# A change to a kernel

A Trainium2 kernel in Tile. Each change is traced through the code before it is run; then its result is given, and at the end why.

## The inputs

From the reference program:

~~~python
D_MODEL = 2048
BATCH = 1
SEQ = 128
DEPTH = 1
DEC_BATCH = 1
DEC_SEQ = 512
PAST_LEN = 128
GRID_W = 64
MLA_HEADS = 8
QK_NOPE = 128
QK_ROPE = 64
V_HEAD = 128
Q_LORA = 512
KV_LORA = 256
MLA_WIDTH = MLA_HEADS * V_HEAD
ROPE_AXIS_FREQS = QK_ROPE // 4
ROPE_THETA = 10000.0
Q_BLOCK = 128
RWKV_HEADS = 16
RWKV_HEAD = 64
RWKV_WIDTH = RWKV_HEADS * RWKV_HEAD
DECAY_LORA = 64
ICLR_LORA = 64
GATE_LORA = 128
MIX_WIDTH = MLA_WIDTH + RWKV_WIDTH
OFF_KV = Q_LORA
OFF_KR = OFF_KV + KV_LORA
OFF_RW = OFF_KR + QK_ROPE
RW_COLS = 3 * RWKV_WIDTH + DECAY_LORA + ICLR_LORA + GATE_LORA
IN_COLS = OFF_RW + RW_COLS
D_FF = ((8 * D_MODEL + 3 * 256 - 1) // (3 * 256)) * 256
LN_EPS = 1e-5
RMS_EPS = 1e-6
GN_EPS = 64e-5
ALPHA = (2.0 * DEPTH) ** 0.25
BETA = (8.0 * DEPTH) ** -0.25
kernel_name = "hymba_mla_rwkv7_flow_step"
F32 = jnp.float32
~~~

The reference program's inputs, by name, type and shape:

~~~text
x_prompt: float32 [1, 128, 2048]
x_sample: float32 [1, 512, 2048]
cache_ckv: float32 [1, 1, 128, 256]
cache_krope: float32 [1, 1, 128, 64]
state_wkv_fwd: float32 [1, 1, 16, 64, 64]
state_wkv_bwd: float32 [1, 1, 16, 64, 64]
c: float32 [1, 2048]
c_ctx: float32 [2048]
w_mod: float32 [1, 2048, 12288]
b_mod: float32 [1, 12288]
w_in: float32 [1, 2048, 4160]
q_norm_g: float32 [1, 512]
kv_norm_g: float32 [1, 256]
w_uq: float32 [1, 512, 1536]
w_uk: float32 [1, 256, 1024]
w_uv: float32 [1, 256, 1024]
tok_shift_mu: float32 [1, 3328]
w0_fwd: float32 [1, 1024]
w_up_fwd: float32 [1, 64, 1024]
a0_fwd: float32 [1, 1024]
a_up_fwd: float32 [1, 64, 1024]
w0_bwd: float32 [1, 1024]
w_up_bwd: float32 [1, 64, 1024]
a0_bwd: float32 [1, 1024]
a_up_bwd: float32 [1, 64, 1024]
g_up: float32 [1, 128, 1024]
k_k: float32 [1, 1024]
k_a: float32 [1, 1024]
r_k: float32 [1, 1024]
gn_g: float32 [1, 1024]
gn_b: float32 [1, 1024]
w_out: float32 [1, 2048, 2048]
ln1_g: float32 [1, 2048]
ln1_b: float32 [1, 2048]
w_ffn_gate: float32 [1, 2048, 5632]
w_ffn_up: float32 [1, 2048, 5632]
w_ffn_down: float32 [1, 5632, 2048]
ln2_g: float32 [1, 2048]
ln2_b: float32 [1, 2048]
~~~

## The kernel

This version passes the check below. Parts that the changes do not touch are left out, as marked.

~~~python
import math
from contextlib import ExitStack
import concourse.bass as bass
import concourse.tile as tile
from concourse import mybir
from concourse._compat import with_exitstack
F32 = mybir.dt.float32
F32R = mybir.dt.float32r
AF = mybir.ActivationFunctionType
ALU = mybir.AluOpType
AX = mybir.AxisListType
PSUM = bass.MemoryType.PSUM
P = 128
NS = 512
NP = 128
NT = NS + NP
HN = NT // 2
NK = NT + NP
HK = NK // 2
D = 2048
KT = D // P
# ... lines 22 to 32 left out
VEC = {}
_off = 0
for _n, _w in (("bmod", 192), ("qg", 4), ("kvg", 2), ("mu", 26), ("w0", 16), ("a0", 16), ("kk", 8), ("ka", 8),
               ("rk", 8), ("gng", 8), ("gnb", 8), ("ln1g", 16), ("ln1b", 16), ("ln2g", 16), ("ln2b", 16)):
    VEC[_n] = (_off, _w)
    _off += _w
NV = _off
CST = {}
_off = 0
for _n, _w in (("ident", 128), ("gmask", 128), ("lmask", 32), ("par", 2), ("blk", 128), ("cen", 128), ("blk2", 2), ("sel", 2),
               ("ones", 1), ("rst", 384), ("rot", 128)):
    CST[_n] = (_off, _w)
    _off += _w
NC_ = _off
N_S = 12
N_E = 3
N_W = 6
N_RAW = 3
GROUPS = ((0, 2), (2, 2), (4, 4), (8, 4), (12, 4))
N_PART = 3
TURN = 0.5
W_HOP = 2.4
M_HOP = 4.9
FIRST = (8.0, 7.0, 6.0)
RANK_R = 0
RANK_S = 1
RANK_W = 2
RANK_A = 3
RANK_Q = 3
RANK_M = 4
HOPS = ({"load": 3.73, "pow": 3.84, "kk": 1.18, "dec": 1.25, "prep": 1.68, "vr": 2.17, "tv": 0.36, "bk": 0.36, "gram": 1.35,
         "inv": 12.0, "d32": 1.2, "d32b": 1.92, "d64": 1.44, "d64b": 1.44, "x": 0.48, "s": 0.85, "p": 0.72,
         "bon0": 0.92, "bon": 0.36, "cen0": 0.0, "cen": 0.36, "ysq": 0.28, "pow2": 3.84, "gup0": 0.0, "gup": 0.36,
         "wm": 5.98, "ev": 1.0, "sq": 3.77},
        {"load": 3.69, "pow": 2.76, "kk": 0.42, "dec": 1.0, "prep": 3.6, "vr": 1.2, "tv": 0.85, "bk": 0.54, "gram": 1.35,
         "inv": 14.0, "d32": 1.51, "d32b": 1.96, "d64": 1.3, "d64b": 1.44, "x": 0.61, "s": 0.85, "p": 0.72,
         "bon0": 0.94, "bon": 0.36, "cen0": 0.0, "cen": 0.51, "ysq": 0.71, "pow2": 3.84, "gup0": 0.0, "gup": 0.36,
         "rms": 2.33, "krs": 7.15, "rope": 0.6, "sc": 0.0, "turn": 0.0, "val": 0.0})
N_WS = 2
# ... lines 72 to 78 stand in the diff
NORM1 = "V"
# ... lines 80 to 85 stand in the diff
N_BOTH = 3
NORM3 = "V"
class Tensor:
    def __init__(self, eng):
        self.eng, self.now = eng, 0.0
    def matmul(self, out, lhsT, rhs, start, stop, share=1.0):
        n = 1
        for s in rhs.shape[1:]:
            n *= s
        k, m = lhsT.shape[0], lhsT.shape[-1]
        if rhs.dtype == F32R and n >= 256:
            t = n
        else:
            t = 4 * max(n, 16) * (0.25 if m <= 32 and n > 64 else 0.7 if m <= 32 else 0.8 if m <= 64 else 1.0)
        self.now += share * t / 2400.0
        self.eng.matmul(out, lhsT, rhs, start=start, stop=stop)
    def transpose(self, out, x, ident):
        self.now += 0.11
        self.eng.transpose(out, x, ident)
class Job:
    def __init__(self, gen, rank):
        self.gen, self.rank, self.ready, self.done, self.result = gen, rank, 0.0, False, None
class Jobs:
    def __init__(self, pe):
        self.pe, self.live = pe, []
    def spawn(self, gen, rank):
        job = Job(gen, rank)
        job.ready = self.pe.now
        self.live.append(job)
        return job
    def step(self):
        free = [j for j in self.live if not isinstance(j.ready, Job) or j.ready.done]
        for j in free:
            if isinstance(j.ready, Job):
                j.ready = self.pe.now
        now = max(self.pe.now, min(j.ready for j in free))
        job = min((j for j in free if j.ready <= now), key=lambda j: j.rank)
        self.pe.now = now
        try:
# ... lines 125 to 133 left out
def step_kernel(ctx: ExitStack, tc: tile.TileContext, a: dict, o: dict, upto: int = 99, npairs: int = NPAIR, dbg=None):
    nc = tc.nc
    HOP = dict(HOPS[0])
    V, A, G, DMA = nc.vector, nc.scalar, nc.gpsimd, nc.sync
    T = Tensor(nc.tensor)
    cp = ctx.enter_context(tc.tile_pool(name="cp", bufs=1))
    sctx = ExitStack()
    sp = sctx.enter_context(tc.tile_pool(name="sp", bufs=1))
    acc_ps = sctx.enter_context(tc.tile_pool(name="accps", bufs=2, space=PSUM))
    m_ps = sctx.enter_context(tc.tile_pool(name="mps", bufs=3, space=PSUM))
    dram = ctx.enter_context(tc.tile_pool(name="dram", bufs=1, space=bass.MemoryType.DRAM))
    uid = [0]
    def nm(s):
        uid[0] += 1
        return f"{s}_{uid[0]}"
    def tile_(name, n, tag, bufs, dtype=F32):
        return sp.tile([P, n], dtype, tag=tag, name=nm(name), bufs=bufs)
    rctx = ExitStack()
    rp = rctx.enter_context(tc.tile_pool(name="rp", bufs=1))
    def rtile(name, n, tag, bufs, dtype=F32):
        return rp.tile([P, n], dtype, tag=tag, name=nm(name), bufs=bufs)
    def slot(name, dtype=F32):
# ... lines 156 to 166 left out
    def xps():
        return m_ps.tile([P, 512], F32, tag="x", name=nm("x"), bufs=1)
    vec = cp.tile([P, NV], F32, name="vec")
    DMA.dma_start(out=vec, in_=a["vecs"])
    cst = sp.tile([P, CST["rot"][0]], F32, name="cst")
    DMA.dma_start(out=cst, in_=a["consts"][:, :CST["rot"][0]])
    def vcol(name, i=0, n=1):
        return vec[:, VEC[name][0] + i: VEC[name][0] + i + n]
    def con(name):
        return cst[:, CST[name][0]: CST[name][0] + CST[name][1]]
    ident = con("ident")
    mhalf = cp.tile([P, 16], F32, name="mhalf")
    G.memset(mhalf, -0.5)
    def tt(eng, out, x, y, op):
        eng.tensor_tensor(out=out, in0=x, in1=y, op=op)
# ... lines 182 to 187 left out
        V.scalar_tensor_tensor(out=out, in0=x, scalar=s, in1=y, op0=op0, op1=op1)
    def act(out, x, f, bias=0.0, scale=1.0):
        A.activation(out, x, f, bias=bias, scale=scale)
# ... lines 191 to 200 left out
    def load_raw(src):
        raw = tile_("raw", 512, "raw", N_RAW)[:, :src.shape[-1]]
        DMA.dma_start(out=raw, in_=src)
        return raw
    def split_w(r):
# ... lines 206 to 209 left out
        tt(V, lo, r, hi.bitcast(F32), ALU.subtract)
        return hi, lo
    def split_x(x, mk, n=NT):
        hi, lo = mk("xh", F32R), mk("xl", F32R)
        A.copy(hi[:, :n], x)
        tt(V, lo[:, :n], x, hi[:, :n].bitcast(F32), ALU.subtract)
        return hi, lo
    def mm3(ps, w, cols, x, first, last):
        (wh, wl), (xh, xl) = w, x
        for i, (ww, xx) in enumerate(((wh, xh), (wh, xl), (wl, xh))):
# ... lines 220 to 227 left out
    class Weights:
        def __init__(self, srcs):
            self.srcs = iter(srcs)
            self.raw, self.ahead = None, None
            self.get()
            self.get()
        def get(self):
            w, self.ahead = self.ahead, None if self.raw is None else split_w(self.raw)
            src = next(self.srcs, None)
            self.raw = None if src is None else load_raw(src)
            return w
    def big(ps, ws, xs):
        for g in range(len(xs) // 4):
            yield from granule(ps, ws.get(), g, xs)
    def tiles(srcs, n, g0=0):
        return (src[g0 + g] for src in srcs for g in range(n))
    def run(gen):
        for _ in gen:
# ... lines 246 to 252 left out
    def wmod_first(n, c0, w):
        m = 1024 // w
        held = []
        for k in range(0, KT, m):
            raw = rtile("wm", 2 * NT, "w", N_W)[:, :1024].rearrange("p (k c) -> p k c", k=m)
            DMA.dma_start(out=raw, in_=a["w_mod"][n, k: k + m, :, c0: c0 + w].rearrange("k p c -> p k c"))
            held += [raw[:, j] for j in range(m)]
# ... lines 260 to 263 left out
    def wmod_ahead(n):
        for k in range(0, KT, 4):
            raw = hp.tile([P, 2048], F32, tag="wm4", name=nm("wm4"), bufs=1).rearrange("p (k c) -> p k c", k=4)
            DMA.dma_start(out=raw, in_=a["w_mod"][n, k: k + 4].rearrange("k p c -> p k c"))
            yield HOP["wm"]
            for j in range(4):
                yield raw[:, j]
    def wmod_chunk(n, raws, c0=0, w=512):
        ps = xps()
        kt = 0
        for raw in raws:
            if isinstance(raw, float):
                yield raw
                continue
            g = kt % 4
            T.matmul(ps[32 * g: 32 * g + 32, :w], cs[:, 2 * kt: 2 * kt + 32], raw, start=kt < 4, stop=kt >= 12)
            kt += 1
        ev = edge("ev")
        V.tensor_copy(ev[:, :w], ps[:, :w])
        yield HOP["ev"]
        p2 = xps()
        nb = w // P
        for b in range(nb):
            T.matmul(p2[:, 2 * b: 2 * b + 2], ev[:, b * P: b * P + P], con("sel"), start=True, stop=True)
# ... lines 288 to 304 left out
    hp = hctx.enter_context(tc.tile_pool(name="hp", bufs=1))
    ct = hp.tile([P, KT, 2], F32, name="ct")
    DMA.dma_start(out=ct, in_=a["cT"])
    cs = hp.tile([P, 2 * KT + 30], F32, name="cs")
    G.memset(cs, 0.0)
    ctt = hp.tile([P, KT, 2], F32, name="ctt")
    act(ctt, ct, AF.Tanh, scale=0.5)
    ts(V, ctt, ctt, 0.5, 0.5)
    tt(V, cs[:, :2 * KT], ctt.rearrange("p k c -> p (k c)"), ct.rearrange("p k c -> p (k c)"), ALU.mult)
    def hslot(name, dtype=F32):
        return hp.tile([P, NT], dtype, tag="hs", name=nm(name), bufs=32)
    rkv_d = [[dram.tile([P, NT], F32, name=f"rkv{i}{j}") for j in range(3)] for i in range(npairs)]
    att_d = [dram.tile([P, NT], F32, name=f"att{j}") for j in range(7)]
    mix_d = [dram.tile([P, NT], F32, name=f"mix{j}") for j in range(16)]
    def long(name):
        return rtile(name, 2 * NT, "w", N_W)
    def token_shift(p0, p1, mi, mk=edge):
        u, t, s = mk("u"), mk("t"), mk("us")
        G.memset(u[:, 0:1], 0.0)
        G.memset(u[:, 513:514], 0.0)
        G.memset(u[:, 642:643], 0.0)
# ... lines 326 to 328 left out
        tt(G, t[:, :641], u[:, 0:641], u[:, 2:643], ALU.add)
# ... lines 330 to 337 left out
    part = [slot("part") for _ in range(N_PART)]
    jobs = Jobs(T)
    order = ExitStack()
    order.enter_context(tc.manual_schedule(engines={mybir.EngineType.PE}))
    def first_mods():
        for k0, nk in GROUPS:
# ... lines 344 to 346 left out
            for kt in range(k0, k0 + nk):
                x, h = slot("x"), edge("h")
                DMA.dma_start(out=x, in_=a["xT"][kt])
                h1.append(modulate(x, h, hslot, 0, 1, kt))
# ... lines 351 to 357 left out
    def low_rank():
        for cols, t in token_shift(ps0[:, 0, :HN], ps0[:, 1, :HN], 0):
# ... lines 360 to 367 left out
            tt(V, xl[0:64, cols], t[0:64], xw[0:64, cols].bitcast(F32), ALU.subtract)
            tt(V, xl[64:128, cols], t[64:128], xa[64:128, cols].bitcast(F32), ALU.subtract)
# ... lines 370 to 374 left out
    def first_tiles():
        fs = (0, *range(2, 2 + N_PART), 1)
        ws = Weights(a["w_in"][f, k0 // 4][:, k0 % 4 * P: (k0 % 4 + nk) * P] for k0, nk in GROUPS for f in fs)
        for k0, nk in GROUPS:
            last = k0 + nk == KT
# ... lines 380 to 382 left out
            for f in fs:
                w = ws.get()
                if f < 2:
                    for k in range(nk):
                        kt = k0 + k
                        yield from mm3((ps0, ps1)[f], w, k * P, h1[kt], kt == 0, kt == KT - 1)
# ... lines 389 to 392 left out
                for hs in (slice(0, HN), slice(HN, NT)):
                    ps = mps()[:, :HN]
                    for k in range(nk):
                        xh, xl_ = h1[k0 + k]
                        for i, (ww, xx) in enumerate(((w[0], xh), (w[0], xl_), (w[1], xh))):
# ... lines 398 to 406 left out
    def main():
        yield from first_tiles()
        fs = list(range(2 + N_PART, ATT_POS)) + list(range(26, 30)) + list(range(ATT_POS, 26)) + list(range(30, 33))
        ws = Weights(tiles([a["w_in"][f] for f in fs], 4))
        for f in fs:
# ... lines 412 to 419 left out
            if f < 32:
                stats.append(jobs.spawn(squares(f - 26, t), RANK_Q))
    def squares(j, t):
# ... lines 423 to 431 left out
        if j in (3, 5):
            ts(V, s_, s_, 1.0 / (512, 256)[j // 4], RMS_EPS)
            tt(G, s_, s_, mhalf[:, :5], ALU.pow)
# ... lines 435 to 448 left out
    for t in nd_bufs + u_bufs:
        G.memset(t, 0.0)
    def inverse(mab, more=0.0):
# ... lines 452 to 459 left out
        G.memset(tb, 0.0)
        G.memset(tb[:, 0:256:17], 1.0)
# ... lines 462 to 511 left out
        ps = mps()
# ... lines 513 to 531 left out
        ps = bank()
# ... lines 533 to 535 left out
    def spread(st, n, ps2=None):
        outs = []
        w_ = P // n
        for q, (c0, w) in enumerate(SPL):
            ps = mps() if ps2 is None else ps2[:, q, :]
            for j in range(w // P):
                c = c0 // P + j
                for e in range(n):
                    lhs = st[:, c * n + e: c * n + e + 1].broadcast_to([P, w_])
                    T.matmul(ps[w_ * e: w_ * e + w_, j * P: j * P + P], lhs, ident, start=True, stop=True)
            outs.append(ps)
        return outs
    def rpow(src, n, eps, scale, floor=False):
# ... lines 549 to 554 left out
        tt(G, rt[:, :n], st[:, :n], mhalf[:, :n], ALU.pow)
# ... lines 556 to 560 left out
    def rwkv_load(i):
        sh = {"carry": rtile("cy", 2 * C, "cy", 1)}
        raw = load_raw(a["lora"][i])
        lw = sh["lw"] = rtile("lw", 512, "lw", 1, F32R)
        A.copy(lw, raw)
        for r_, c_ in ((slice(64, 128), slice(0, 256)), (slice(0, 64), slice(256, 512))):
            tt(V, lw[r_, c_], raw[r_, c_], lw[r_, c_].bitcast(F32), ALU.subtract)
        for j, n in enumerate("rkv"):
# ... lines 569 to 577 left out
        for (c0, w), ps in zip(SPL, spread(rn, 2)):
# ... lines 579 to 582 left out
    def rwkv_decays(i, j, sh):
        k, kk, lw, ks = (sh[n] for n in ("k", "kk", "lw", "ks"))
        ld, ta = slot("ld"), slot("ta")
        for g, sg_ in enumerate(SEG):
# ... lines 587 to 608 left out
        for g, sg_ in enumerate(SEG):
            stt(nb[:, sg_], ta[:, sg_], 1.0, turn(kk[:, sg_], g, j), ALU.add, ALU.mult)
        ts(V, ta, ta, ka_h[:, i: i + 1], ka_c[:, i: i + 1])
        for g, sg_ in enumerate(SEG):
            tt(V, ta[:, sg_], ta[:, sg_], turn(k[:, sg_], g, j), ALU.mult)
        for g, sg_ in enumerate(SEG):
            n_ = ks[:, sg_]
            src = turn(ta[:, sg_], g, j)
            if j == 0:
                A.copy(n_, src)
            else:
                tt(G, n_, n_, src, ALU.add)
        return dict(ld=ld, ta=ta, dd=dd, nb=nb, dc=dc)
    def rwkv_prep(i, j, sh, u):
# ... lines 623 to 625 left out
        pr = u["pr"] = [wide("pr") for _ in range(2)]
        dd5 = ch(dd)
        for h in range(2):
# ... lines 629 to 631 left out
            for g, es in enumerate(CHS):
# ... lines 633 to 637 left out
                tt(G, pr[h][rh, es, 1, :], rv_, dd5[rh, es, :], ALU.mult)
# ... lines 639 to 641 left out
    def rwkv_turned(i, j, sh, u):
        nk, cy = u["nk"], sh["carry"]
        sv_, bk = u["sv"], u["bk"]
        for h in range(2):
            if j == 0:
                for d, q in ((0, 0), (1, 6)):
                    DMA.dma_start(out=sv_[rows(h), q, h, :], in_=a["states"][d, i, rows(h)])
                G.memset(sv_[rows(h), 4, h, :], 0.0)
            else:
                G.tensor_copy(sv_[rows(h), 2:7:4, h, :], cy[rows(h)].rearrange("p (d v) -> p d v", v=C))
                G.memset(sv_[rows(h), 0, h, :], 0.0)
        yield 0.4
        for e0, n in EG:
            ps = mps()
            for e in range(n):
                T.transpose(ps[:, e * P: e * P + P], nk[:, e0 + e].rearrange("p b t -> p (b t)"), ident)
            A.copy(bk[:, e0: e0 + n].rearrange("p c b t -> p (c b t)"), ps[:, :n * P])
            yield HOP["bk"]
    def rwkv_grams(i, j, sh, u):
        nk, pr, v = u["nk"], u["pr"], sh["v"]
        sv_, zv, u["bk"] = u["sv"], u["zv"], _ = wide("sv"), wide("zv"), wide("bk")
        mab, mrb = u["mab"], u["mrb"] = ch(slot("mab")), ch(slot("mrb"))
        def values(g):
# ... lines 665 to 667 left out
            for c in range(w_ // C):
                for h in range(2):
                    T.matmul(ps[hrow(h), cc(c)], src[rows(h), cc(c)], ident[rows(h), rows(h)], start=True, stop=True)
# ... lines 671 to 673 left out
        for n_, (e0, n) in enumerate(EG):
# ... lines 675 to 688 left out
            if n_:
                values(n_ - 1)
            yield 2 * HOP["gram"]
    EG = ((0, 4), (4, 4), (8, 2))
    def rwkv_chain(i, j, sh, u):
# ... lines 694 to 697 left out
            sh["fs"] = rtile("fs", 2 * C, "fs", 2)
            sh["y"] = slot("y")
        y, fs = sh["y"], sh["fs"]
# ... lines 701 to 712 left out
        def outputs(e):
# ... lines 714 to 716 left out
            for l, q in enumerate(qs_):
# ... lines 718 to 720 left out
            for l, q in enumerate(qs_):
# ... lines 722 to 724 left out
            for l, q in enumerate(qs_):
# ... lines 726 to 731 left out
        for e in range(4):
            qs_ = lanes(e)
            px = mps()
            for l, q in enumerate(qs_):
# ... lines 736 to 741 left out
            for h in range(2):
                rh = rows(h)
                if 0 in ls:
                    tt(G, lane2(sd, h), both(sv_, h, e), dc[rh, first[0] + e: first[1] + e + 1: gap].unsqueeze(2).broadcast_to([C, 2, C]),
                       ALU.mult)
                if 2 in ls:
                    ts(G, sd[rh, cc(2)], sv_[rh, qs_[2], h, :], dc[rh, qs_[2]: qs_[2] + 1])
# ... lines 749 to 753 left out
            for l, q in enumerate(qs_):
# ... lines 755 to 790 left out
    def rwkv_post(i, sh):
        ks, y = sh["ks"], sh["y"]
        gw = rtile("gw", P, "gw", 1)
        DMA.dma_start(out=gw, in_=a["g_up"][i])
        ysq, sg = slot("ysq"), slot("sg")
        DMA.dma_start(out=sg, in_=sg_d)
# ... lines 797 to 807 left out
        for (c0, w), ps in zip(SPL, spread(rn, 2)):
            tt(V, y[:, c0: c0 + w], y[:, c0: c0 + w], ps[:, :w], ALU.mult)
        act(y, y, AF.Identity, bias=vcol("gnb", i), scale=vcol("gng", i))
        tt(G, y, y, ks, ALU.add)
# ... lines 812 to 817 left out
        for out, src in ((slice(0, 256), slice(0, 256)), (slice(256, NS), slice(384, NT)), (slice(NS, NT), slice(256, 384))):
            DMA.dma_start(out=mix_d[8 + i][:, out], in_=y[:, src])
    def rwkv():
# ... lines 821 to 835 left out
        last = None
        for i in range(npairs):
            for j in range(2):
                yield from rwkv_prep(i, j, sh, u)
                yield from rwkv_grams(i, j, sh, u)
                turned = jobs.spawn(rwkv_turned(i, j, sh, u), TURN)
                side = jobs.spawn(beside_second(i, sh) if j else beside_first(i, sh, last), RANK_S)
                u["u"] = yield from inverse(u["mab"], FIRST[2] if i + j == 0 else 0.0)
                yield turned
                yield from rwkv_chain(i, j, sh, u)
                last = (i, sh)
                yield side
                if side.result:
                    sh, u = side.result
        yield from rwkv_post(*last)
    def wmods(first):
        yield first
        for n in range(8, 24):
            yield from wmod_chunk(n, wmod_ahead(n))
    mods = jobs.spawn(first_mods(), RANK_W)
    if upto >= 2:
        jobs.spawn(rwkv(), RANK_R)
    mg = jobs.spawn(main(), RANK_M)
    if upto >= 3:
        wm = jobs.spawn(wmods(mods), RANK_W)
    jobs.run(mg)
    if upto >= 3:
        for job in (wm, *stats):
            jobs.run(job)
    hctx.close()
    if upto < 3:
        jobs.run()
        order.close()
        if dbg and "rw" in dbg:
            t = edge("dbg")
            DMA.dma_start(out=t[:, :NT], in_=mix_d[8])
            DMA.dma_start(out=dbg["rw"], in_=t[:, :NT])
        rctx.close()
        return
# ... lines 875 to 880 stand in the diff
    def kslot(name, dtype=F32):
        return ap_.tile([P, NK], dtype, tag="ak", name=nm(name), bufs=N_K)
    def rms(j0, n, gname, mk):
        raw = []
        for j in range(n):
            t = mk("araw")
            DMA.dma_start(out=t[:, :NT], in_=att_d[j0 + j])
            raw.append(t)
        yield HOP["rms"]
        pss = spread(rms_s[:, 0:5] if j0 == 0 else rms_s[:, 5:10], 1, acc())
        for j in range(n):
# ... lines 892 to 897 stand in the diff
        cks = []
        for j in range(2):
            c = ckv[j]
            A.copy(c[:, NT:NK], c[:, NS:NT])
            DMA.dma_start(out=o["ckv"][j], in_=c[:, NT:NK])
            DMA.dma_start(out=c[:, NS:NT], in_=a["ckv_c"][:, j, :])
            hi, lo = kslot("ch", F32R), kslot("cl", F32R)
            A.copy(hi, c)
            tt(V, lo, c, hi.bitcast(F32), ALU.subtract)
            cks.append((hi, lo))
        del ckv, c
        cosn, sinn = edge("cos"), edge("sin")
        DMA.dma_start(out=cosn[:, :NS], in_=a["rope"][0])
        DMA.dma_start(out=sinn[:, :NS], in_=a["rope"][1])
        rot = ap_.tile([P, P], F32, name="rot")
        DMA.dma_start(out=rot, in_=a["consts"][:, CST["rot"][0]:])
        def rope(x):
            ps = mps()
            T.matmul(ps, rot, x[:, :NS], start=True, stop=True)
            t = aslot("rp")
            tt(V, t[:, :NS], ps, sinn[:, :NS], ALU.mult)
            tt(G, x[:, :NS], x[:, :NS], cosn[:, :NS], ALU.mult)
            tt(V, x[:, :NS], x[:, :NS], t[:, :NS], ALU.add)
        krs = kslot("krs")
        DMA.dma_start(out=krs[:, :NS], in_=att_d[6][:, :NS])
        DMA.dma_start(out=krs[:, NS:NT], in_=a["kr_c"])
        DMA.dma_start(out=krs[:, NT:NK], in_=att_d[6][:, NS:NT])
        DMA.dma_start(out=o["krope"], in_=krs[0:64, NT:NK])
        yield HOP["krs"]
        rope(krs)
        krh = kslot("krh", F32R)
        krl = [kslot("krl", F32R) for _ in range(2)]
        A.copy(krh, krs)
        for h in range(2):
            G.memset(krl[h][rows(1 - h)].bitcast(F32), 0.0)
            tt(V, krl[h][rows(h)], krs[rows(h)], krh[rows(h)].bitcast(F32), ALU.subtract)
        del krs
        yield 0.0
        aw = Weights([x for i in range(4) for x in (a["w_uq"][8 + i], a["w_uv"][i], a["w_uq"][2 * i], a["w_uk"][2 * i],
                                                    a["w_uq"][2 * i + 1], a["w_uk"][2 * i + 1])])
        def uq():
            ps = acc()
            w = aw.get()
# ... lines 941 to 943 left out
        def rope_part():
            ps = yield from uq()
            q = aslot("qr")
# ... lines 947 to 949 left out
            t = aslot("qt")
            for h in range(2):
                DMA.dma_start(out=t[rows(1 - h)], in_=q[rows(h)])
            hi = aslot("qi", F32R)
            A.copy(hi, t)
            out = [aslot("qx", F32R) for _ in range(2)]
            for h in range(2):
                A.copy(out[h][rows(h)], q[rows(h)])
                ro = rows(1 - h)
                tt(V, out[h][ro], t[ro], hi[ro].bitcast(F32), ALU.subtract)
            return out
        def nope_part():
            ps = yield from uq()
            hi, lo = aslot("qh", F32R), aslot("ql", F32R)
            act(sv(hi), pv(ps), AF.Copy, scale=SCALE)
            stt(sv(lo), pv(ps), SCALE, sv(hi).bitcast(F32), ALU.mult, ALU.subtract)
            return hi, lo
        def keys():
            wh, wl = aw.get()
            ps = acc()
            for k in range(2):
                xh, xl_ = cks[k]
                for i, (w, x) in enumerate(((wh, xh), (wh, xl_), (wl, xh))):
# ... lines 973 to 978 left out
            tt(V, kv(lo), ps[:, :, :HK], kv(hi).bitcast(F32), ALU.subtract)
            return hi, lo
        def values_of_pair():
            wh, wl = aw.get()
            vs = [kslot("vS"), kslot("vS")]
            for c0, n in ((0, 4), (4, 2)):
                ps = acc()
                for c in range(n):
                    i = 0
                    for k in range(2):
                        ws_ = slice(256 * k, 256 * k + 256)
                        ks_ = slice((c0 + c) * P, (c0 + c) * P + P)
                        for x, w in ((cks[k][0], wh), (cks[k][1], wh), (cks[k][0], wl)):
# ... lines 992 to 1006 left out
        def prepare(hd):
            if hd % 2 == 0:
                qx = yield from rope_part()
                vs = yield from values_of_pair()
            else:
                qx, vs = (heads[hd - 1][n] for n in ("qx", "vs"))
# ... lines 1013 to 1015 left out
            heads[hd] = dict(q=q, qx=qx, k=k, vs=vs, vS=vs[hd % 2], out=aslot("att"))
        def product(ps, hd, qs, ks):
            hh = heads[hd]
            (qh, ql), (kh, kl), qx = hh["q"], hh["k"], hh["qx"][hd % 2]
            for l, r, n in ((qh[:, qs], kh[:, ks], 0), (qh[:, qs], kl[:, ks], 1), (ql[:, qs], kh[:, ks], 2),
                            (qx[:, qs], krh[:, ks], 3), (qx[:, qs], krl[hd % 2][:, ks], 4)):
                T.matmul(ps, l, r, start=n == 0, stop=n == 4)
        def scores(hd, qb):
            ps = acc()
            for hf in range(2):
                product(ps[:, hf, :HN], hd, slice(qb * P, qb * P + P), slice(hf * HN, hf * HN + HN))
                yield 0.0
            p = aslot("P")
            rc = softmax(pv(ps), sv(p))
            ts(G, p, p, rc, 0.0)
            return p
        def prompt_scores(hd):
            hh = heads[hd]
            ps = mps()
            product(ps[:, :2 * P], hd, slice(NS, NT), slice(NS, NK))
            ps = ps[:, P:]
            p = hh["pp"] = ap_.tile([P, 2 * P], F32, tag="pp", name=nm("pp"), bufs=1)
            rc = softmax(ps[:, :P].unsqueeze(1), p[:, :P].unsqueeze(1))
            ts(G, p[:, :P], p[:, :P], rc, 0.0)
        def prompt_turn(hd):
            p = heads[hd]["pp"]
            ps = mps()
            T.transpose(ps[:, :P], p[:, :P], ident)
            A.copy(p[:, P:2 * P], ps[:, :P])
        def prompt_values(hd):
            hh = heads[hd]
            ps = mps()
            T.matmul(ps[:, :P], hh["vS"][:, NT:NK], hh["pp"][:, P:2 * P], start=True, stop=True)
            A.copy(hh["out"][:, NS:NT], ps[:, :P])
        def turned(p):
            pt = aslot("PT")
            pp = acc()
            for h_, (c0, w) in enumerate(SPL):
                for c in range(w // P):
                    T.transpose(pp[:, h_, c * P: c * P + P], p[:, c0 + c * P: c0 + c * P + P], ident)
            for h_, (c0, w) in enumerate(SPL):
                (V.tensor_copy if h_ else A.copy)(pt[:, c0: c0 + w], pp[:, h_, :w])
            return pt
        def values(hd, qb, pt):
            hh = heads[hd]
            qs = slice(qb * P, qb * P + P)
            if qb == 0:
                hh["po"] = xps()
            for c in range(5):
# ... lines 1065 to 1071 stand in the diff
            hd, qb = divmod(n, 4)
            yield 3.0 if n + 2 >= 32 else HOP["turn"]
            pt = turned(ps_.pop(0))
            yield 0.0
            if qb == 1 and hd < 7:
                yield from prepare(hd + 1)
            if n + 2 < 32:
# ... lines 1079 to 1084 stand in the diff
    jobs.spawn(attention(), RANK_A)
    jobs.run()
    order.close()
    actx.close()
    rctx.close()
    if dbg and "mix" in dbg:
        for j in range(16):
            t = edge("dbg")
            DMA.dma_start(out=t[:, :NT], in_=mix_d[j])
            DMA.dma_start(out=dbg["mix"][j], in_=t[:, :NT])
    sctx.close()
    if upto < 4:
        return
    fp = ctx.enter_context(tc.tile_pool(name="fp", bufs=1, reuse_waits="tile"))
# ... lines 1099 to 1114 stand in the diff
        tt(V, lo, x, hi.bitcast(F32), ALU.subtract)
    def operands(n, first, eng=V, early=None):
        out = [None] * n
        def second(b1, b2, e=None):
            if e:
                p1, h2_, l2_ = e
                tt(V, b1[:, H1], b1[:, H2], b1[:, H1], ALU.subtract)
                split_to(b2[:, H2], h2_[:, H2], l2_[:, H2])
            else:
                p1, h2_, l2_ = fslot("p1", F32R), fslot("p2", F32R), fslot("p2", F32R)
                split_to(b1[:, H1], p1[:, H1], p1[:, H2])
                tt(G, b1[:, H1], b1[:, H2], b1[:, H1], ALU.subtract)
                split_to(b2, h2_, l2_)
            tt(V, b1[:, H2], b2[:, H2], b1[:, H2], ALU.subtract)
            return b1, b2, p1, h2_, l2_
        def third(b1, b2, p1, h2_, l2_):
            ht, lt, hu, lu = fslot("t1", F32R), fslot("t1", F32R), fslot("t2", F32R), fslot("t2", F32R)
            split_to(b1, ht, lt)
            tt(eng, b2[:, H2], b2[:, H2], b1[:, H1], ALU.subtract)
            tt(eng, b2[:, H1], b2[:, H1], b2[:, H2], ALU.subtract)
            split_to(b2, hu, lu)
            return {1: (p1[:, H1], p1[:, H2]), 2: (h2_[:, H1], l2_[:, H1]), 3: (h2_[:, H2], l2_[:, H2]),
                    5: (ht[:, H1], lt[:, H1]), 7: (ht[:, H2], lt[:, H2]), 6: (hu[:, H2], lu[:, H2]), 4: (hu[:, H1], lu[:, H1])}
        for t in range(n + 2):
            if t < n:
                out[t] = first(t)
            if 0 <= t - 1 < n:
                out[t - 1] = second(*out[t - 1], *([early[t - 1]] if early else []))
            if 0 <= t - 2 < n:
                out[t - 2] = third(*out[t - 2])
        return out
    ORDER = (1, 7, 5, 6, 4, 2, 3)
    class Quads:
        def __init__(self, gen):
            self.gen = gen(self)
            self.buf, self.beside, self.first = [], None, []
            for _ in range(N_Q - 1):
                self.push()
        def push(self):
            u = next(self.gen, None)
            if u is not None:
                self.buf.append(u)
            if self.beside:
                self.beside.step()
        def get(self):
            self.push()
            return self.buf.pop(0)
        def load(self, src):
            w = src.shape[-1]
            raw = ftile("raw", 512, "raw", N_R)[:, :w]
            DMA.dma_start(out=raw, in_=src)
            return raw
        def split(self, r):
            w = r.shape[-1]
            hi, lo = ftile("qh", 512, "qh", N_Q, F32R)[:, :w], ftile("ql", 512, "ql", N_Q, F32R)[:, :w]
            split_to(r, hi, lo)
            return hi, lo
        def plain(self, srcs):
            raw, self.first = self.first, []
            for src in srcs:
                raw.append(self.load(src))
                if len(raw) > 4:
                    yield self.split(raw.pop(0))
            for r in raw:
                yield self.split(r)
        def units(self, pairs, begun, follow):
            nxt = None
            for n, src in enumerate(pairs):
# ... lines 1183 to 1190 left out
                def ahead(k):
# ... lines 1192 to 1194 left out
                    elif follow:
                        self.first.append(self.load(follow.pop(0)))
                for g in gs:
                    if n >= begun:
                        yield self.split(q[0, g])
                for g in gs:
                    s3 = ftile("raw", 512, "raw", N_R)[:, :src.shape[-1]]
                    tt(G, s3, q[0, g], q[2, g], ALU.subtract)
# ... lines 1203 to 1206 left out
                for g in gs:
                    tt(V, q[0, g], q[2, g], q[0, g], ALU.subtract)
# ... lines 1209 to 1214 left out
                for g in gs:
                    if n >= begun:
                        yield self.split(q[1, g])
                    tt(G, q[1, g], q[1, g], q.pop((0, g)), ALU.subtract)
# ... lines 1219 to 1222 left out
    def product(qs, ops, ng, m):
        npr = len(ops) // ng
        ps = bank()[:, :HN]
        for g in range(ng):
            wh, wl = qs.get()
            for k in range(npr):
                i_ = g * npr + k
                xh, xl_ = ops.operand(i_, m) if isinstance(ops, Fetch) else ops[i_][m]
                cs_ = slice(k * P, k * P + P)
                for i, (w, x) in enumerate(((wh, xh), (wh, xl_), (wl, xh))):
                    T.matmul(ps, w[:, cs_], x, start=i + k + g == 0, stop=i == 2 and k == npr - 1 and g == ng - 1)
        return ps
    def begin(qs, ops, ng, out, u1):
        A.copy(u1, product(qs, ops, ng, 1))
        out(0, 0, product(qs, ops, ng, 2), u1)
    def strassen(qs, ops, ng, out, u1=None, beside=None):
        bk = {}
        for m in [m for m in ORDER if m > 2 or u1 is None]:
            ps = bk[m] = product(qs, ops, ng, m)
# ... lines 1242 to 1254 left out
    def plain(qs, ops, ng, halves, out, beside=()):
        npr = len(ops) // ng
        for m in range(2):
            ps = [bank()[:, :HN] for _ in halves]
            for q in range(2):
                for g in range(ng):
                    wh, wl = qs.get()
                    for k in range(npr):
                        cs_ = slice(k * P, k * P + P)
                        for t, n in zip(ps, halves):
                            xh, xl_ = ops.plain(g * npr + k, q, n)
                            for i, (w, x) in enumerate(((wh, xh), (wh, xl_), (wl, xh))):
                                T.matmul(t, w[:, cs_], x, start=q + g + k + i == 0,
# ... lines 1268 to 1281 left out
    class Norm:
# ... lines 1283 to 1287 left out
        def add(self, z, later=None, eng=G):
            z = z[:, self.cols]
            if self.c is None:
                self.c, self.s1, self.s2 = (r[:, self.cols] for r in self.rooms or [fslot(n_) for n_ in ("nc", "ns1", "ns2")])
                for c in range(0, self.w, HN):
                    ps = bank()
                    T.matmul(ps[:, :HN], one, z[:, c: c + HN], start=True, stop=True)
                    act(self.c[:, c: c + HN], ps[:, :HN], AF.Copy, scale=1.0 / P)
                tt(V, self.s1, z, self.c, ALU.subtract)
                act(self.s2, self.s1, AF.Square)
            else:
                d, q = self.temp("nd"), self.temp("nq")
                tt(V, d, z, self.c, ALU.subtract)
# ... lines 1301 to 1304 left out
                else:
                    later.append(lambda: tt(V, self.s2, self.s2, q, ALU.add))
        def total(self):
            ps = bank()[:, :self.w]
            T.matmul(ps, one, self.s1, start=True, stop=True)
            return ps
        def sums(self, total=None):
            p = self.p
            out = bank(), bank()
            for ps, sq in zip(out, (self.s1, self.s2)):
                for c in range(5):
                    T.matmul(ps[:p, c: c + 1], sq[:, c * p: c * p + p], one[:, 0:1], start=True, stop=True)
            ps = self.total() if total is None else total
            self.mean = self.s1
            stt(self.mean, ps, -1.0 / D, self.c, ALU.mult, ALU.subtract)
            return out
        def stats(self, a1, a2, eps):
            p = self.p
            m1, m2, v, rs = (ftile(n_, 8, "st", 8)[:p, :5] for n_ in ("m1", "m2", "v", "rs"))
            ts(V, m1, a1[:p, :5], -1.0 / D, 0.0)
            tt(V, m2, m1, m1, ALU.mult)
            stt(v, a2[:p, :5], 1.0 / D, m2, ALU.mult, ALU.subtract)
            ts(V, v, v, 1.0, eps)
            tt(G, rs, v, mhalf[:p, :5], ALU.pow)
            return rs
        def spread(self, rs):
            p, self.rstd = self.p, self.s2
            ps = bank()
            for q in range(5):
                T.matmul(ps[:, q * p: q * p + p], rs[:, q: q + 1].broadcast_to([p, P]), idn[:p, :p], start=True, stop=True)
            A.copy(self.rstd, ps[:, :self.w])
        def done(self, eps):
            self.spread(self.stats(*self.sums(), eps))
        def apply(self, z, how):
            z = z[:, self.cols]
            if how != "T":
                tt(G if how == "G" else V, z, z, self.mean, ALU.add)
                tt(V, z, z, self.rstd, ALU.mult)
                return
            for c in range(0, self.w, HN):
                hs = slice(c, c + HN)
                ps = bank()[:, :HN]
                T.matmul(ps, idn, z[:, hs], start=True, stop=False)
                T.matmul(ps, one[0:1, :], self.mean[0:1, hs], start=False, stop=True)
                tt(V, z[:, hs], ps, self.rstd[:, hs], ALU.mult)
    NF2 = NFF // 2
    h_d = [[dram.tile([P, NT], F32, name=f"hd{j}{n}") for n in range(7)] for j in range(NF2)]
    z_d = [[dram.tile([P, NT], F32, name=f"zd{c}{j}") for j in range(16)] for c in range(5)]
    w_pairs = []
    for j in range(NF2):
        w_pairs += [a["w_gate"][j], a["w_up"][j]]
    w_pairs += [a["w_down4"][j][:, c: c + 1] for c in range(4) for j in range(8)]
    w_pairs += [a["w_down"][j] for j in range(8)]
    def sequence(q):
# ... lines 1359 to 1371 stand in the diff
                        yield w[k, g]
        yield from q.plain(granules())
        last = [w[k, g] for w in w_pairs[-8:] + w_pairs[N_BOTH - 8:] for k in range(4) for g in range(2)]
        yield from q.units(w_pairs[:-8], N_PRE, last)
        yield from q.plain(last)
    def loaded(src, name):
        t = fslot(name)
        DMA.dma_start(out=t, in_=src)
        return t
    hg, hb = ftile("hg", 32, "hg", 1).rearrange("p (f c) -> p f c", c=2), ftile("hb", 32, "hb", 1).rearrange("p (f c) -> p f c", c=2)
    for c in range(2):
        sc, sh = mod[:, 64:80, c], mod[:, 48:64, c]
        tt(V, hg[:, :, c], sc, vcol("ln1g", 0, 16), ALU.mult)
        tt(V, hb[:, :, c], sc, vcol("ln1b", 0, 16), ALU.mult)
        tt(V, hb[:, :, c], hb[:, :, c], sh, ALU.add)
    def hidden(f, n):
        z = z1[f]
        norms[n].apply(z, (NORM0, NORM1)[n][f % len((NORM0, NORM1)[n])])
        hs = (H1, H2)[n]
        DMA.dma_start(out=z_d[0][f][:, hs], in_=z[:, hs])
        if dbg and "x2" in dbg:
            t = tmp("dbg")
            act(t, z[:, hs], AF.Identity, bias=vcol("ln1b", f), scale=vcol("ln1g", f))
            DMA.dma_start(out=dbg["x2"][f][:, hs], in_=t)
# ... lines 1396 to 1409 stand in the diff
    def first_half(i):
        p1, h2_, l2_ = fslot("p1", F32R), fslot("p2", F32R), fslot("p2", F32R)
        for f, hi, lo in ((2 * i, p1[:, H1], p1[:, H2]), (2 * i + 1, h2_[:, H1], l2_[:, H1])):
            hidden(f, 0)
            split_to(z1[f][:, H1], hi, lo)
        early.append((p1, h2_, l2_))
    for n in range(2):
        if n:
            ms[0].clear()
        for f in range(KT):
            if n == 0:
                z1.append(fslot("z"))
                if f == 0:
                    rooms = [fslot(n_) for n_ in ("nc", "ns1", "ns2")]
                    for t in norms:
                        t.rooms = rooms
            z = z1[f]
# ... lines 1427 to 1444 stand in the diff
            if n == 0 and f == SP_END:
                loads.close()
            if n and f == DONE0:
                norms[0].done(LN_EPS / ALPHA ** 2)
            if n and f >= E_OFF and (f - E_OFF) % 2 == 0:
                first_half((f - E_OFF) // 2)
    while len(early) < 8:
        first_half(len(early))
    ms.clear()
    def hidden1(i):
        for f in (2 * i, 2 * i + 1):
            hidden(f, 1)
        b = z1[2 * i: 2 * i + 2]
        z1[2 * i: 2 * i + 2] = None, None
        return b
    def gate(s):
        def out(m, n, ps, u):
            t = s[m][:, n * HN: n * HN + HN]
            tt(V, t, ps, u, ALU.add)
            act(t, t, AF.Silu)
        return out
    def up(s):
        def out(m, n, ps, u):
            t, c = s[m][:, n * HN: n * HN + HN], tmp("c")
            tt(V, c, ps, u, ALU.add)
            tt(G, t, t, c, ALU.mult)
        return out
    def stored(i, b1, b2):
        def put(n, x, hi, lo):
            split_to(x, hi, lo)
            for q, t in enumerate((hi, lo)):
                DMA.dma_start(out=h_d[i][n + q], in_=t.bitcast(F32))
        if i >= NF2 - LAST:
            put(0, b1, fslot("p1", F32R), fslot("p1", F32R))
            yield
            put(2, b2, fslot("p2", F32R), fslot("p2", F32R))
            return
        p1 = fslot("p1", F32R)
        split_to(b1[:, H1], p1[:, H1], p1[:, H2])
        DMA.dma_start(out=h_d[i][0], in_=p1.bitcast(F32))
        tt(G, b1[:, H1], b1[:, H2], b1[:, H1], ALU.subtract)
        yield
        put(5, b2, fslot("p2", F32R), fslot("p2", F32R))
        tt(G, b1[:, H2], b2[:, H2], b1[:, H2], ALU.subtract)
# ... lines 1489 to 1491 left out
        tt(G, b2[:, H2], b2[:, H2], b1[:, H1], ALU.subtract)
        yield
        tt(G, b2[:, H1], b2[:, H1], b2[:, H2], ALU.subtract)
        yield
        put(3, b2, fslot("t2", F32R), fslot("t2", F32R))
    class Fetch:
        def __init__(self, k0, n):
            self.k0, self.t, self.room, self.count = k0, [[None] * 7 for _ in range(n)], 0, 0
# ... lines 1500 to 1524 left out
        def released(self, n):
            self.every = 1
            for m in ORDER:
                self.room += n * {1: 1, 5: 2, 4: 2, 3: 2}.get(m, 0)
                yield
    begun, beside = [], None
    ops = [{1: (e[0][:, H1], e[0][:, H2]), 2: (e[1][:, H1], e[2][:, H1])} for e in early]
    for w in range(N_PRE):
        if w % 2 == 0:
            s, u1 = [fslot("s"), fslot("s")], fslot("u1")
            begun.append((s, u1))
        begin(qs, ops, 2, (gate, up)[w % 2](s), u1[:, (H1, H2)[w % 2]])
# ... lines 1537 to 1542 left out
    loads = ExitStack()
    fetch = Fetch(0, 4)
    for j in range(NF2):
        if j == NF2 - 1:
            loads.enter_context(tc.manual_schedule(engines={mybir.EngineType.SP}))
        s, u1 = begun.pop(0) if begun else ([fslot("s"), fslot("s")], None)
        for w, out in enumerate((gate(s), up(s))):
            if w and j == NF2 - 1:
                qs.beside, beside = fetch, fetch.released(8)
            strassen(qs, ops, 2, out, None if u1 is None else u1[:, (H1, H2)[w]], beside=beside)
            if w == 0:
                for _ in beside or ():
# ... lines 1555 to 1559 left out
    rooms = [fslot(n_) for n_ in ("nc", "ns1", "ns2")]
# ... lines 1561 to 1565 left out
        DMA.dma_start(out=o["yT"][f][:, hs], in_=z[:, hs])
# ... lines 1567 to 1592 left out
    for c, (npr, ng) in enumerate(sizes):
        ops, k0 = fetch, k0 + npr
        fetch = qs.beside = Fetch(k0, sizes[c + 1][0]) if c < 4 else None
        if c == 4:
            break
        for j in range(8):
            if j == (1 if c else 3):
                fetch.room = N_F - 7 * npr - 7
            z = ahead.pop((c, j))
            beside = moved(c, j, npr)
            strassen(qs, ops, ng, gated(5, 2 * j, z), beside=beside)
            for _ in beside:
# ... lines 1605 to 1612 left out
    for j in range(8):
        if j == 1:
            loads.close()
# ... lines 1616 to 1620 left out
        plain(qs, ops, ng, (1, 0) if j < N_BOTH else (1,), gated(5, 2 * j, z))
# ... lines 1622 to 1627 left out
    order.enter_context(tc.manual_schedule(engines={mybir.EngineType.PE, mybir.EngineType.DVE}))
# ... lines 1629 to 1643 left out
    for j in range(N_BOTH, 8):
        plain(qs, ops, ng, (0,), gated(5, 2 * j, z1[2 * j: 2 * j + 2]), beside)
        for z in z1[2 * j: 2 * j + 2]:
            norms[0].add(z, later, V if j == 7 else G)
# ... lines 1648 to 1654 left out
    for f in range(KT):
        z = z1[f][:, H1]
        if f % 3 < 2:
            tt(V, z, z, last.mean, ALU.add)
            centred.append(z)
            continue
        ps = bank()[:, :HN]
        T.matmul(ps, idn, z, start=True, stop=False)
        T.matmul(ps, one[0:1, :], last.mean[0:1, :], start=False, stop=True)
        centred.append(ps)
        if f == 2:
            last.spread(rs)
    for f in range(KT):
# ... lines 1668 to 1673 left out
        DMA.dma_start(out=o["yT"][f][:, H1], in_=z)
    order.close()
def _constants():
    import numpy as np
    c = np.zeros((P, NC_), np.float32)
    def put(name, m):
        c[:, CST[name][0]: CST[name][0] + CST[name][1]] = m
    put("ident", np.eye(P))
# ... lines 1682 to 1687 left out
    hd = np.arange(P) // 64
    blk = (hd[:, None] == hd[None, :]).astype(np.float32)
    put("blk", blk)
    put("cen", np.eye(P) - blk / 64)
    put("blk2", np.stack([hd == 0, hd == 1], 1))
# ... lines 1693 to 1710 left out
def _layout(x):
# ... lines 1712 to 1716 left out
    out["xT"] = ca(xa.T.reshape(KT, P, NT))
    out["cT"] = ca(np.stack([g["c"][0], g["c_ctx"]], 1).reshape(KT, P, 2).transpose(1, 0, 2))
    out["w_mod"] = ca(g["w_mod"][0].reshape(KT, P, 24, 512).transpose(2, 0, 1, 3))
# ... lines 1720 to 1759 left out
    out["w_out"] = ftiles(g["w_out"][0])
# ... lines 1761 to 1765 left out
    out["consts"], out["rope"] = _constants()
    return out
_OUTS = {"yT": (KT, P, NT), "ckv": (2, P, P), "krope": (64, P), "states": (NPAIR, P, 2, C)}
# ... lines 1769 to 1788 left out
~~~

## The check

Each version is built for the chip and then run in the instruction-level simulator with its race detector on. The run must end, and the outputs must be finite and agree with the reference within bounds. A version can fail by a data race, a semaphore race, a deadlock, NaN or inf, wrong values, a read of memory that it has not written, or a refusal by the build. The simulator fills memory that was never written with NaN and refuses most reads of bytes that still belong to an earlier tile. Tile gives a tile its slot at its first write; tiles of one tag take their slots in the order in which the code first writes them, while other ready work may be reordered; a deadlock over slots is found when the kernel is built.

## Change 1, to the kernel above

~~~diff
--- before.py
+++ after.py
@@ -72,7 +72,7 @@
 ATT_POS = 23
 N_A = 18
 N_K = 12
-N_F = 63
+N_F = 62
 N_Q = 4
 N_R = 10
 NORM0 = "V"
@@ -80,6 +80,8 @@
 N_PRE = 6
 DONE0 = 0
 E_OFF = 1
+GAP0 = 688
+GAP1 = 8
 SP_END = 12
 DONE1 = 0
 LAST = 6
@@ -875,6 +877,7 @@
     HOP.update(HOPS[1])
     SCALE = 1.0 / math.sqrt(192.0)
     actx = ExitStack()
+    early_p = ctx.enter_context(tc.tile_pool(name="ep", bufs=1, side="right"))
     ap_ = actx.enter_context(tc.tile_pool(name="ap", bufs=1, reuse_waits="tile"))
     def aslot(name, dtype=F32):
         return ap_.tile([P, NT], dtype, tag="as", name=nm(name), bufs=N_A)
@@ -892,6 +895,7 @@
             for (c0, w), ps in zip(SPL, pss):
                 stt(raw[j][:, c0: c0 + w], raw[j][:, c0: c0 + w], vcol(gname, j), ps[:, :w], ALU.mult, ALU.mult)
         return raw
+    begun = []
     def attention():
         qn = [split_x(t, aslot) for t in (yield from rms(0, 4, "qg", aslot))]
         ckv = yield from rms(4, 2, "kvg", kslot)
@@ -1065,7 +1069,8 @@
                 T.matmul(hh["po"][:, qs], hh["vS"][:, c * P: c * P + P], pt[:, c * P: c * P + P], start=c == 0, stop=c == 4)
             if qb == 3:
                 A.copy(hh["out"][:, :NS], hh["po"])
-                DMA.dma_start(out=mix_d[hd], in_=hh["out"])
+                (DMA if hd < 7 else G).dma_start(out=mix_d[hd], in_=hh["out"])
+        begun_raw = []
         yield from prepare(0)
         ps_ = [(yield from scores(0, 0)), (yield from scores(0, 1))]
         for n in range(32):
@@ -1079,6 +1084,18 @@
                 ps_.append((yield from scores(*divmod(n + 2, 4))))
             if qb < 3:
                 (prompt_scores, prompt_turn, prompt_values)[qb](hd)
+            if n == 29:
+                begun_raw.extend([aslot("braw")] + [aslot("bmx") for _ in range(4)])
+                DMA.dma_start(out=begun_raw[0][:, :512], in_=a["w_out"][0][2])
+                for k, t in enumerate(begun_raw[1:]):
+                    DMA.dma_start(out=t[:, :HN], in_=mix_d[8 + k][:, :HN])
+            if n == 31:
+                for k, t in enumerate(begun_raw):
+                    w = HN if k else 512
+                    hl = early_p.tile([P, 2 * w], F32R, name=f"begun{k}")
+                    A.copy(hl[:, :w], t[:, :w])
+                    tt(V, hl[:, w:], t[:, :w], hl[:, :w].bitcast(F32), ALU.subtract)
+                    begun.append(hl)
             yield 1.5 if n + 2 >= 32 else HOP["val"]
             values(hd, qb, pt)
             yield 0.0
@@ -1099,16 +1116,17 @@
     b_ps = ctx.enter_context(tc.tile_pool(name="bps", bufs=8, space=PSUM, reuse_waits="tile"))
     def ftile(name, n, tag, bufs, dtype=F32):
         return fp.tile([P, n], dtype, tag=tag, name=nm(name), bufs=bufs)
+    idn = fp.tile([P, P], F32, name="idn")
+    one = fp.tile([P, P], F32, name="one")
+    fp.tile([P, GAP0], F32, name="gap0")
+    for n_, c_, k_, d_ in (("ev", HN, 8, F32), ("raw", 512, N_R, F32), ("qh", 512, N_Q, F32R), ("ql", 512, N_Q, F32R), (None, GAP1, 1, F32)):
+        fp.tile([P, c_], d_, name="lay_" + (n_ or "gap1"), **(dict(tag=n_, bufs=k_) if n_ else {}))
     def fslot(name, dtype=F32):
         return ftile(name, NT, "fs", N_F, dtype)
     def tmp(name, dtype=F32):
         return ftile(name, HN, "ev", 8, dtype)
     def bank():
         return b_ps.tile([P, 512], F32, tag="b", name=nm("b"))
-    idn = fp.tile([P, P], F32, name="idn")
-    DMA.dma_start(out=idn, in_=a["consts"][:, CST["ident"][0]: CST["ident"][0] + P])
-    one = fp.tile([P, P], F32, name="one")
-    G.memset(one, 1.0)
     H1, H2 = slice(0, HN), slice(HN, NT)
     def split_to(x, hi, lo):
         A.copy(hi, x)
@@ -1359,13 +1377,16 @@
         def granules():
             for n in range(2):
                 for f in range(KT):
-                    for g in range(4):
+                    for g in range(4) if n + f else (3, 0, 1):
                         for j in range(4) if n + f == 0 else ():
                             if j == 1:
                                 yield a["w_out"][f][g]
                             mixed(4 * g + j, 0)
                         if n + f:
                             yield a["w_out"][f][g]
+                    if n + f == 0:
+                        DMA.dma_start(out=idn, in_=a["consts"][:, CST["ident"][0]: CST["ident"][0] + P])
+                        G.memset(one, 1.0)
             for w in w_pairs[:N_PRE]:
                 for k in range(2):
                     for g in range(2):
@@ -1396,14 +1417,14 @@
         for o_, w, cnd in ((0, 192, 0), (192, 128, 1)) if n else ((0, HN, 0),):
             zz = z[:, n * HN + o_: n * HN + o_ + w]
             act(zz, zz, AF.Identity, bias=hb[:, f, cnd: cnd + 1], scale=hg[:, f, cnd: cnd + 1])
-    ms = [[], []]
+    ms = [[None] * KT, [None] * KT]
+    ms[0][8:12] = begun[1:]
     def mixed(j, n):
         x, t = tmp("mx"), fslot("mh", F32R)
         DMA.dma_start(out=x, in_=mix_d[j][:, (H1, H2)[n]])
         split_to(x, t[:, H1], t[:, H2])
-        ms[n].append(t)
+        ms[n][j] = t
     loads = ExitStack()
-    loads.enter_context(tc.manual_schedule(engines={mybir.EngineType.SP}))
     qs = Quads(sequence)
     z1, early = [], []
     norms = [Norm(n * HN, HN, 64) for n in range(2)]
@@ -1427,18 +1448,21 @@
             hs = (H1, H2)[n]
             DMA.dma_start(out=z[:, hs], in_=a["xT"][f][:, hs])
             ps = bank()
-            for g in range(4):
-                wh, wl = qs.get()
+            for i_ in range(4):
+                g = i_ if n + f else (2, 3, 0, 1)[i_]
+                wh, wl = qs.get() if n + f + i_ else (begun[0][:, :512], begun[0][:, 512:])
                 for k in range(4):
                     x = ms[n][4 * g + k]
                     cs_ = slice(k * P, k * P + P)
                     for i, (w, hl) in enumerate(((wh, H1), (wh, H2), (wl, H1))):
-                        T.matmul(ps[:, :HN], w[:, cs_], x[:, hl], start=g + k + i == 0, stop=g * k * i == 18)
+                        T.matmul(ps[:, :HN], w[:, cs_], x[:, hl], start=i_ + k + i == 0, stop=i_ * k * i == 18)
             for o_, w, cnd in ((0, 192, 0), (192, 128, 1)) if n else ((0, HN, 0),):
                 zz = z[:, n * HN + o_: n * HN + o_ + w]
                 stt(zz, ps[:, o_: o_ + w], mcol(2, f, cnd), zz, ALU.mult, ALU.add)
             if n == 0:
                 mixed(f, 1)
+            if n + f == 0:
+                loads.enter_context(tc.manual_schedule(engines={mybir.EngineType.SP}))
             if f:
                 for t in z1[:2] if f == 1 else z1[f: f + 1]:
                     norms[n].add(t)
~~~

### Trace

1. The hunks in order.
- `N_F` 63 → 62: one slot fewer for tag "fs" in pool `fp`, [128, 640] fp32, 2560 B per partition.
- New constants `GAP0 = 688`, `GAP1 = 8`.
- New pool `early_p` ("ep", `side="right"`), entered on `ctx`, opened while `sp`, `rp` are live.
- New list `begun` before `attention`.
- The store of `mix_d[7]` moves from the SP queue to GpSimd; new list `begun_raw`.
- At n == 29: five more "as" slots, loaded from `w_out[0][2]` and `mix_d[8..11][:, :HN]`. At n == 31: five F32R tiles in `early_p`, hi/lo split.
- `idn`, `one` declared first in `fp`; tiles `gap0`, `lay_ev`, `lay_raw`, `lay_qh`, `lay_ql`, `lay_gap1` declared; the `idn` DMA and `one` memset removed here.
- `granules`: for n+f == 0 the groups are (3, 0, 1); the `idn` DMA and `one` memset are issued after them.
- `ms` becomes indexed, `ms[0][8:12] = begun[1:]`; the SP manual schedule no longer opens before `Quads`.
- Main loop: group order (2, 3, 0, 1) for the first tile, first weights from `begun[0]`, start/stop by `i_`; the SP manual schedule opens after f == 0.

2. Weight sequence. Old stream: 4 yields per (n, f). New stream for (0,0): three yields, g = 3, 0, 1 (at `j == 1`). Consumer for (0,0): i_=0 → g=2, `n + f + i_` = 0, uses `begun[0]`, no `get`. i_=1 → g=3, get #1 = `w_out[0][3]`. i_=2 → g=0, get #2. i_=3 → g=1, get #3. At (0,1): i_=0, get #4 = `w_out[1][0]`, g = 0. At (1,15): g = i_. Counts match, 127 gets against 127 yields. `begun[0]` is [P, 1024], hi in `:512`, lo in `512:`, as it was written. `begun[1..4]` are [P, 640] with hi at `:320` = H1 and lo at `320:` = H2, the layout `mixed` gives; k=0..3 reads `mix_d[8+k]` into `ms[0][8+k]`. Indices agree.

3. Are the `ms[0]` entries filled before they are indexed? While sources remain, `plain` yields a split only when `len(raw) > 4`. `Quads.__init__` pushes 3 times, so it pulls 5, 6, 7 sources. Source 3 (g=1) is yielded at j == 1; pulling source 4 resumes the generator through `mixed(5..7, 0)`, the `idn` DMA and the memset. All of that is traced during the first push. So `ms[0][12..15]`, `[0..7]` are set, and `[8..11]` come from `begun`, before the main loop. `ms[1][f]` is set by `mixed(f, 1)` for f = 0..15 during n = 0. `ms[0].clear()` at n=1 leaves `ms[1]` whole. No `None` is indexed.

4. `idn` and `one`: the first printed reader is `Norm.add` (`T.matmul(ps[:, :HN], one, ...)`, first at f == 1), then `sums`, `total` and `spread`. Both writes are traced in the first push of step 3, earlier in program order; the read-after-write is an ordinary tile dependency. Closed by the generator order.

5. PSUM flags. `start=i_ + k + i == 0` holds on the first matmul only; `i_ * k * i == 18` with i_, k ≤ 3 and i ≤ 2 holds only at 3·3·2, the last. The Trainium skill, "PSUM — Partial Sum Buffer", says the first matmul of a group clears the bank's written-bits and the rest add; one group per `bank()` tile, so the reordering changes only the summation order.

6. Name `begun`. Line `begun, beside = [], None` rebinds it in `step_kernel` later. The main loop, which reads `begun[0]`, stands before that line; `attention` has finished appending by `jobs.run()`. `ms[0][8:12] = begun[1:]` copies four references, keeping the length 16. No clash.

7. Is `mix_d[8..11]` written before the read at n == 29? Writer: `rwkv_post(i)`, `DMA.dma_start(out=mix_d[8 + i][:, out], ...)`, covering 0:256, 256:512, 512:640. The read takes 0:320, two of those stores. Program order depends on `Jobs`: `rwkv` has rank 0, `attention` rank 3, interleaved by `pe.now`. Post of pair i is traced beside pair i+1 (`beside_first(i, sh, last)`, body left out). Needed: pairs 0..3 posted by attention step 29 of 32. `rwkv` starts with `main` and has already run through the whole `w_in` phase before `attention` is spawned, has the better rank, and `HOPS[1]` carries values for both streams, so they overlap; pair 3 of 8 is half-way, step 29 is near the end of attention. The exact clock cannot be formed from the printed lines. If traced earlier, the `mix_d` DRAM tiles give the DMA-to-DMA wait that the Trainium skill, "DMA: Bandwidth & Descriptors", says is required, since a shared queue does not order a store and a load. Likely closed, not proved.

8. Slots of "as" (N_A = 18) at n = 29 (hd 7, qb 1). No `prepare` runs for hd 7. Live, at most: head 7's qh, ql, qx pair (4), `out` (1), P tiles (2), PT (1): 8. `qn` is 8 tiles, last read in `prepare(7)` at n=25. `heads` may still hold head 6's q and out (3). With `qn` released: 8 + 3 + 5 = 16 ≤ 18. Would a held `qn` overflow it? Its last readers are already traced, so its release depends on nothing later than n=29. During an even `prepare` the passing code holds qn 8, old q/qx 3, one P, one PT, and new q, t, hi, qx pair (5): about the full 18; at n=29 eight of those are free and five are taken. After n=29: PT(30), PT(31); `scores(31)` is issued at n=29 before the hunk. The braw tiles are freed by the n=31 splits, which wait only on their DMAs. No cycle is visible.

9. Read widths: braw written `:512`, read `:512`; bmx written `:HN`, read `:HN`. No unwritten column is touched. `A.copy` to F32R and `tt(V, lo, x, hi.bitcast(F32))` are the operand forms of `split_x`; hi and lo are disjoint columns of one tile, both start at partition 0.

10. Space. `early_p`: 4096 + 4·2560 = 14336 B. Attention phase: `ap_` 18·2560 + 12·3072 + 1024 + 512 = 84480 B; `sp` and `rp` tags are left out, so the total cannot be formed; `hp` (32·2560 + 8192 = 90112 plus small tiles) is closed before, so `ap_` + `early_p` = 98816 is about 8 KiB above what `hp` held. Final phase: fs 62·2560 = 158720, ev 10240, raw 20480, qh+ql 16384, idn+one 1024, gap0 2752, gap1 32, st 256, hg+hb 256: 210144. Adding 14336 gives 224480, plus `cp` (`vec` 372·4 = 1488, `mhalf` 64, and whatever is left out, such as `mod`): 226032 or more. The Trainium skill, "SBUF — State Buffer", gives 224 KiB = 229376 active, about 212992 after the descriptor scratch. Which applies? The passing version holds 161280 + 47104 + 1024 + 512 + 1552 = 211472, plus 768 if `mod` [96, 2] fp32 lives in `cp`: 212240, just under about 208 KiB, and its GpSimd use leaves the scratch question unprinted. The passing total thus sits close to 208 KiB. The new one is 211472 − 2560 + 14336 (+2784 of gaps) = 223248 to 226032. `early_p` sits on `ctx` and is never closed before `fp` opens. One slot dropped (2560 B) does not pay for 14336 B. The new GpSimd `dma_start` is SWDGE and needs the scratch rings.

11. Remaining: `lay_*` and gap tiles are never written, so take no slot of their tags. `mix_d[7]` by GpSimd is a plain fp32 SBUF→DRAM copy, legal; its reader `mixed(7, 0)` depends on the tile.

12. Weighing. Indices, flags and first writes close. Possible faults: step 7 (order of jobs), step 8 (slots). The byte count in step 10 exceeds about 208 KiB by about 10 KiB or more on printed lines and fits only if nearly all 229376 B are usable (226032 + 768 = 226800 would fit). That the passing total stops near the 208 KiB mark points to that limit, and a build refusal comes before any run. Forecast: no space at build.

Verdict before the run: the build refuses it (chance of passing: 45 in 100).

### Result

The version deadlocked.

~~~text
DeadlockException: Deadlock detected!
Tile t2_3437_21122 (needed by I-21128, InstTensorTensor from kernel.py::183) is waiting for a slot of tag 'fs' of pool 'fp' (bufs=62); all of that tag's slots are held by p1_3065_19157, p1_3098_19336, p1_3131_19515, p1_3164_19694, p1_3197_19873, p1_3230_20052, p1_3263_20231, p1_3296_20410, p2_3066_19158, p2_3067_19159, p2_3099_19337, p2_3100_19338, p2_3132_19516, p2_3133_19517, p2_3165_19695, p2_3166_19696, p2_3198_19874, p2_3199_19875, p2_3231_20053, p2_3232_20054, p2_3264_20232, p2_3265_20233, p2_3297_20411, p2_3298_20412, s_3299_20425, s_3339_20614, s_3371_20772, t1_3406_20975, t1_3407_2097 [cut]
Tile qh_3488_21405 (needed by I-21407, InstTensorCopy from kernel.py::1132) is waiting for a slot of tag 'qh' of pool 'fp' (bufs=4); all of that tag's slots are held by qh_3444_21166, qh_3451_21203, qh_3481_21368, qh_3485_21388.
Tile b_3499_21455 (needed by I-21460, InstMatmult from kernel.py::103) is waiting for a slot of tag 'b' of pool 'bps' (bufs=8); all of that tag's slots are held by b_3438_21129, b_3443_21164, b_3450_21202, b_3461_21252, b_3469_21293, b_3475_21331, b_3480_21366, b_3487_21404.
Tile raw_3503_21474 (needed by I-21475, InstDMACopy from kernel.py::1183) is waiting for a slot of tag 'raw' of pool 'fp' (bufs=10); all of that tag's slots are held by raw_3454_21221, raw_3464_21269, raw_3465_21271, raw_3483_21384, raw_3484_21386, raw_3490_21421, raw_3491_21423, raw_3492_21427, raw_3493_21429, raw_3502_21472.
If the tiles on a line above must be live at the same time, raise bufs= for their tag or give some of them another tag.
  line 1804, in kernel: with tile.TileContext(nc, schedule_with_timeline_sim=True) as tc:
~~~

## Trying a fix

`t2_3437` is the last tile of `third` for pair 7: 32 `t1`/`t2` numbers run from 3406 to 3437. Its `lo` needs one more of 62 "fs" slots. The list is cut; recounted, the holders are 24 `p1`/`p2`, 3 `s`, 3 `u1`, 31 `t1`/`t2` and `b2`, which `split_to(b2, hu, lu)` still reads: 62, where 63 are needed. `N_F = 62` set it off; the lines on `qh`, `b` and `raw` likely queue behind it. `begun` spares "fs" tiles only in the main loop's n = 0 products, before this peak. The repair must restore the 63rd slot without more space: one slot is 640 columns, so `GAP0` gives up exactly those, 688 to 48. Removing `early_p` would undo the change; moving a single tile there would leave 62 slots for later phases.

~~~diff
--- before.py
+++ after.py
@@ -73,5 +73,5 @@
 N_A = 18
 N_K = 12
-N_F = 62
+N_F = 63
 N_Q = 4
 N_R = 10
@@ -81,5 +81,5 @@
 DONE0 = 0
 E_OFF = 1
-GAP0 = 688
+GAP0 = 48
 GAP1 = 8
 SP_END = 12
~~~

With 63 slots the last `t2` finds room, and later phases get the old count. The new slot costs 2560 B and the gap returns 2560 B, so the pool total stays that of the failing build. The added "fs" slot comes in front; "ev", "raw", "qh" and "ql" move down over other earlier tiles, which adds waits but likely no cycle. A hidden fault in the job order or the `begun` loads remains possible. Chance of passing: 83 in 100.

The patched version passed the check.

The run confirms that the 63rd "fs" slot ends the deadlock and that the patched version passes; it was not run on a chip. The patch cures the fault for the check. It gives up 640 columns of `GAP0`, so part of the layout the change chose; no run tested that hunk alone or showed that the space was needed. The numbering up to 3437 assumes the left-out call of `operands`. Shrinking `early_p` is another place to find the bytes.

## Why change 1 failed

The rule comes from the message: a tile waits for its first write while every slot of its tag is held. A slot comes back only after its tile's last use, so a source still being read counts beside both of its outputs. Before the change `N_F = 63` met that peak exactly, with no slot to spare. The space fault forecast by the trace did not occur.

On a chip. The build stops while the instructions are being ordered, so no program exists and nothing reaches a chip.

The trace in hindsight. Step 1 noted "one slot fewer for tag "fs"", and step 10 used it only as bytes: "One slot dropped (2560 B) does not pay for 14336 B." No step counted live "fs" tiles. Step 8 made that count for "as" alone.

The printed code gave the peak:
- `first_half` keeps 3 tiles per pair and `third` adds 4, so 8 pairs hold 7·8 = 56.
- `N_PRE = 6` adds 3 `s` and 3 `u1`, giving 62; `begin` writes only `s[0]` of each pair, so `s[1]` has no slot yet.
- `b2` is live while the last `lu` is written, giving 63.

Steps 10 and 12 took 212992 B as the builder's limit because the passing total lay near it. The patched version built, although its printed sum is 225760 B even without the gaps.

Step 10 also miscounted `vec`: it has 360 columns, 1440 B, not 372 and 1488. The passing sum is 211424 B, or 212192 with the assumed `mod`.

To carry over. When a change lowers `bufs` of a tag, count that tag's live tiles at its peak by first write and last read, including a source tile that stays live while its last output is written. A byte total near a limit taken from notes does not replace that count.
